# A change to a kernel

A Trainium2 kernel in raw Bass. Each change is traced through the code before it is run; then its result is given, and at the end why.

## The inputs

From the reference program:

~~~python
D_MODEL = 1024
BATCH = 1
SEQ = 512
DEPTH = 2
DEC_BATCH = 8
DEC_SEQ = 4
PAST_LEN = 2048
PAGE_SIZE = 128
HEAD_DIM = 64
EPS = 1e-6
ROPE_THETA = 10000.0
NEG_INF = -1e30
BIG = 1e9
FOX_HEADS = 8
FOX_WIDTH = FOX_HEADS * HEAD_DIM
FOX_QBLOCK = 128
FOX_GATE_BIAS = 4.0
POOL_WINDOWS = (2, 4, 8, 16)
POOL_GROUPS = len(POOL_WINDOWS)
POOL_WIDTH = D_MODEL - FOX_WIDTH
POOL_GROUP_CH = POOL_WIDTH // POOL_GROUPS
POOL_BUF = max(POOL_WINDOWS) - 1
AB_IN = 3 * FOX_WIDTH + FOX_HEADS + POOL_WIDTH
NSA_HEADS = D_MODEL // HEAD_DIM
NSA_KV_HEADS = 4
NSA_KV_WIDTH = NSA_KV_HEADS * HEAD_DIM
NSA_BRANCHES = 3
NSA_IN = NSA_HEADS * HEAD_DIM + 6 * NSA_KV_WIDTH + NSA_BRANCHES * NSA_HEADS
CMP_BLOCK = 32
CMP_STRIDE = 16
CMP_HIDDEN = 256
SEL_BLOCK = 64
SEL_TOPK = 16
WINDOW = 512
NSA_QBLOCK = 32
D_FF = ((8 * D_MODEL + 3 * 256 - 1) // (3 * 256)) * 256
N_AB = (DEPTH + 1) // 2
N_NSA = DEPTH // 2
kernel_name = 'fox_pool_nsa_adaln_decoder_step'
~~~

The reference program's inputs, by name, type and shape:

~~~text
x_prompt: float32 [1, 512, 1024]
x_sample: float32 [8, 4, 1024]
cache_fox_k: float32 [1, 160, 128, 8, 64]
cache_fox_v: float32 [1, 160, 128, 8, 64]
cache_fox_logf: float32 [1, 160, 128, 8]
state_pool: float32 [1, 8, 15, 512]
cache_nsa_kc: float32 [1, 160, 128, 4, 64]
cache_nsa_vc: float32 [1, 160, 128, 4, 64]
cache_nsa_ks: float32 [1, 160, 128, 4, 64]
cache_nsa_vs: float32 [1, 160, 128, 4, 64]
state_nsa_kw: float32 [1, 8, 512, 4, 64]
state_nsa_vw: float32 [1, 8, 512, 4, 64]
page_table: int32 [8, 16]
c_prompt: float32 [1, 1024]
c_sample: float32 [8, 1024]
w_mod: float32 [2, 1024, 6144]
b_mod: float32 [2, 6144]
norm_mix: float32 [2, 1024]
norm_ffn: float32 [2, 1024]
w_up: float32 [2, 1024, 5632]
w_down: float32 [2, 2816, 1024]
ab_w_in: float32 [1, 1024, 2056]
ab_b_fgate: float32 [1, 8]
ab_q_norm: float32 [1, 64]
ab_k_norm: float32 [1, 64]
ab_pool_map: float32 [1, 4, 128, 128]
ab_pool_scale: float32 [1, 512]
ab_w_out: float32 [1, 1024, 1024]
nsa_w_in: float32 [1, 1024, 2608]
nsa_b_gate: float32 [1, 48]
nsa_q_norm: float32 [1, 64]
nsa_k_norm: float32 [1, 3, 64]
nsa_cmp_pos_k: float32 [1, 32, 64]
nsa_cmp_w1_k: float32 [1, 2048, 256]
nsa_cmp_w2_k: float32 [1, 256, 64]
nsa_cmp_pos_v: float32 [1, 32, 64]
nsa_cmp_w1_v: float32 [1, 2048, 256]
nsa_cmp_w2_v: float32 [1, 256, 64]
nsa_w_out: float32 [1, 1024, 1024]
~~~

## The kernel

This version passes the check below. Parts that the changes do not touch are left out, as marked.

~~~python
from contextlib import ExitStack, contextmanager
import numpy as np
import concourse.bass as bass
from concourse import mybir
F32 = mybir.dt.float32
I32 = mybir.dt.int32
U32 = mybir.dt.uint32
F32R = mybir.dt.float32r
ALU = mybir.AluOpType
ACT = mybir.ActivationFunctionType
AX = mybir.AxisListType
ds = bass.ds
P = 128
D = 1024
KD = D // P
TP = 512
NB = 8
TS = 4
NS = NB * TS
NT = TP + NS
HALF = NT // 2
PT_TILES = TP // P
PAST = 2048
PAGE = 128
HD = 64
# ... lines 26 to 29 left out
FH = 8
DFF = 2816
KF = DFF // P
NSA_BR = 3
# ... lines 34 to 37 left out
NCMP_P = TP // STRIDE - 1
# ... lines 39 to 46 left out
FIRST = 94000
CONST = 6 * P + 2 * NT + 4 * RUN + PT_TILES * NCMP_P + 1 + NSEL + NS + 1
def meal_tile(tile):
    return tile[:, 0:512], tile[:, 512:].rearrange("p (s n) -> p s n", n=2048)
def take(engine, semaphore, value=1):
    engine.wait_ge(semaphore, value)
    engine.sem_clear(semaphore)
class Chain:
    def __init__(self, engine, semaphore):
        self.engine, self.semaphore = engine, semaphore
    def __call__(self, instruction):
        instruction.then_inc(self.semaphore, 1)
        self.engine.wait_ge(self.semaphore, 1)
        self.engine.sem_clear(self.semaphore)
class Kernel:
    def __init__(self, nc, ins, outs):
        self.nc, self.i, self.o = nc, ins, outs
        self.top = ExitStack()
        self.stages = 0
        self.ended = []
    @contextmanager
    def stage(self):
        nc = self.nc
        self.flush()
        self.stages += 1
        number = self.stages
        semaphores, made = ExitStack(), []
        with ExitStack() as held:
            def sb(name, shape, dt=F32):
                return held.enter_context(nc.sbuf_tensor(f"{name}_{number}", shape, dt))
            def sem(name):
                made.append(semaphores.enter_context(nc.semaphore(f"{name}_{number}")))
                return made[-1]
            yield sb, sem
        self.ended.append((semaphores, made))
    def flush(self):
        made = [s for _, m in self.ended for s in m]
# ... lines 84 to 97 left out
    def keep(self, name, shape, dt=F32):
        return self.top.enter_context(self.nc.sbuf_tensor(name, shape, dt))
    def setup(self, early_sem):
        nc, i = self.nc, self.i
        self.ps = self.top.enter_context(nc.psum_tensor("ps", [P, 8, 512], F32))
        ps = self.ps
# ... lines 104 to 108 left out
        self.ident, self.bd, self.rot, self.after, self.dmask = (part(P) for _ in range(5))
# ... lines 110 to 120 left out
        self.X = self.keep("X", [P, KD, NT])
        self.H = self.keep("H", [P, KD, NT])
# ... lines 123 to 127 left out
        self.root = self.beyond("Rfirst", [P, NT], EARLY - 4 * NT)[:, :]
# ... lines 129 to 131 left out
        X, VT, CT, CN = self.X, self.VT, self.CT, self.CN
        with self.stage() as (sb, sem):
# ... lines 134 to 137 left out
            silu, tr, xev, dc, vectors = sem("silu"), sem("tr"), sem("xev"), sem("dc"), sem("vectors")
            sums = {x: sem("x_" + x) for x in ("sq", "added")}
            root = dict(V=sb("V", [P, NT])[:, :], S=sb("S", [P, NT])[:, :], R=self.root, sem={x: sem("n_" + x) for x in ("ms", "v", "ln", "r")})
# ... lines 141 to 227 left out
    def beyond(self, name, shape, pad):
        with ExitStack() as held:
            if pad:
                held.enter_context(self.nc.sbuf_tensor(name + "_pad", [P, pad // 4], F32))
            return held.enter_context(self.nc.sbuf_tensor(name, shape, F32))
    def mod_work(self, name, sem, MR, W, rounds, banks):
        d = dict(rounds=rounds, banks=banks, slots=W.shape[1], W=W, MR=MR)
        d["full"] = [sem(f"{name}_full{n}") for n in range(d["slots"])]
        return d | {x: sem(f"{name}_{x}") for x in ("used", "rows", "turned", "added")}
# ... lines 237 to 266 left out
    def norm_tiles(self, sb, sem, l, which, spare, root=None):
        mod = self.mod
        if root is None:
            S, V, R = spare + [sb(x, [P, NT])[:, :] for x in ("S", "V", "R")[len(spare):]]
        else:
            S, V, R = None, None, root
        n = dict(V=V, R=R, S=S, A=sb("A", [P, KD, 9]), sem={x: sem("n_" + x) for x in self.NORM_SEMS})
        n["sh"] = mod[:, l, 24 * which:24 * which + 8, :]
        n["sc"] = mod[:, l, 24 * which + 8:24 * which + 16, :]
        n["gain"] = self.VT[:, 96 + 16 * which + 8 * l:96 + 16 * which + 8 * l + 8]
        return n
    SQUARES, SUM = 6, 7
    def square(self, act, n, k):
        if k >= 2:
            act.wait_ge(n["added"], k - 1)
        self.nc.scalar.activation(self.H[:, self.SQUARES if k else self.SUM, :], self.X[:, k, :], ACT.Square).then_inc(n["sq"], 1)
    def add_square(self, dve, link, n, k):
        dve.wait_ge(n["sq"], k + 1)
        link(self.nc.vector.tensor_tensor(self.H[:, self.SUM, :], self.H[:, self.SUM, :], self.H[:, self.SQUARES, :], ALU.add))
        dve.sem_inc(n["added"], 1)
    def root_act(self, act, n):
        nc, s = self.nc, n["sem"]
# ... lines 289 to 292 left out
    def root_pe(self, pe, n):
        for half in range(2):
            last = self.nc.tensor.matmul(self.ps[:, half, 0:HALF], self.ones, self.H[:, self.SUM, half * HALF:(half + 1) * HALF], start=True, stop=True)
        last.then_inc(n["sem"]["ms"], 1)
    def root_dve(self, dve, link, n, meanwhile):
        s, V = n["sem"], n["V"]
        dve.wait_ge(s["ms"], 1)
        link(self.nc.vector.tensor_scalar(V.rearrange("p (h n) -> p h n", h=2), self.ps[:, 0:2, 0:HALF], 1.0 / D, EPS, ALU.mult, ALU.add))
        dve.sem_inc(s["v"], 1)
# ... lines 302 to 308 stand in the diff
        act.wait_ge(s["decode"], 1)
        nc.scalar.copy(XH[:, :, TP:NT], H[:, :, TP:NT]).then_inc(s["x_high"], 1)
        for k in range(KD):
            act.wait_ge(s["h"], k + 1)
# ... lines 313 to 318 stand in the diff
    def norm_pe(self, pe, n, meal=None):
        for q in range(meal[1], meal[2]) if meal else ():
            self.mod_bite(pe, meal[0], q)
        if n["V"] is not None:
            self.root_pe(pe, n)
# ... lines 324 to 328 left out
    def norm_dve(self, dve, link, n, XH, XL, cut_first, meal=None):
        nc, ps, X, H, s = self.nc, self.ps, self.X, self.H, n["sem"]
# ... lines 331 to 343 left out
        def low(k):
            dve.wait_ge(s["x_high"], k + 2)
            nc.vector.scalar_tensor_tensor(XL[:, k, 0:TP], H[:, k, 0:TP], sh[:, k, 0:1], XH[:, k, 0:TP].bitcast(F32),
                                           ALU.add, ALU.subtract).then_inc(s["x_cut"], 1)
        for k in range(KD):
            nc.vector.scalar_tensor_tensor(H[:, k, 0:TP], X[:, k, 0:TP], A[:, k, 0:1], R[:, 0:TP], ALU.mult, ALU.mult).then_inc(s["h"], 1)
            if k == 0:
                dve.wait_ge(s["x_high"], 1)
                nc.vector.tensor_tensor(XL[:, :, TP:NT], H[:, :, TP:NT], XH[:, :, TP:NT].bitcast(F32), ALU.subtract).then_inc(s["x_cut"], 1)
# ... lines 353 to 357 left out
    def split(self, link, hi, lo, values):
        link(self.nc.vector.tensor_copy(hi, values))
        return self.nc.vector.tensor_tensor(lo, values, hi.bitcast(F32), ALU.subtract)
    def product(self, banks, w_hi, w_lo, x_hi, x_lo, first, last):
        for w, x, start, stop in ((w_hi, x_hi, first, False), (w_hi, x_lo, False, False), (w_lo, x_hi, False, last)):
# ... lines 363 to 369 stand in the diff
        raw_slots = 2 if K == KD else 1
# ... lines 371 to 377 stand in the diff
            free = [sem(f"w_free{s}") for s in range(raw_slots)]
            cut = [sem(f"w_cut{s}") for s in range(2)]
            used = [sem(f"w_used{s}") for s in range(2)]
            done = [sem(f"mm_done{m}") for m in range(2)]
            pfree = [sem(f"ps_free{m}") for m in range(2)]
            dc, x_high, x_cut, slices = sem("dc"), sem("x_high"), sem("x_cut"), sem("w_slices")
            GROUPS = [range(a, min(a + 4, KL)) for a in range(0, KL, 4)]
            if beside:
                beside.tiles(sb, sem, n_)
            sums = {x: sem("x_" + x) for x in ("new", "sq", "added")} if squares else None
            with nc.Block() as block:
                @block.sync
                def _(sp):
                    def load(j, part):
                        s = part % raw_slots
                        sp.dma_start(RAW[:, s, :, :], w[part * KL * P:(part + 1) * KL * P, ds(j * 256, 256)]
                                     .rearrange("(k p) n -> p k n", p=P)).then_inc(full[s], 16)
                    for s in range(raw_slots):
                        sp.sem_inc(free[s], 1)
# ... lines 397 to 419 left out
                            pe.wait_ge(n_["sem"]["x_cut"], k + 2)
# ... lines 421 to 463 left out
                def _(act):
# ... lines 465 to 468 left out
                    for k in range(0 if norm or made else K):
                        nc.scalar.copy(XH[:, k, :], x[:, k, :]).then_inc(x_high, 1)
                    for j in range(blocks):
                        for m in range(2 if residual is None else 0):
                            take(act, done[m])
                            if m == 1:
                                act.sem_inc(used[1], 1)
                            nc.scalar.copy(out[:, 2 * j + m, :].rearrange("p (h n) -> p h n", h=2),
                                           ps[:, 2 * m:2 * m + 2, 0:HALF]).then_inc(pfree[m], 1)
                        for m in range(2 if squares else 0):
                            act.wait_ge(sums["new"], 2 * j + m + 1)
                            self.square(act, sums, 2 * j + m)
                        if beside:
                            beside.scalar(act, j)
# ... lines 483 to 488 stand in the diff
                            dve.wait_ge(first[1], 16)
                        else:
                            take(dve, full[0], 16)
                        for ks in GROUPS:
# ... lines 493 to 498 stand in the diff
                        s = part % raw_slots
                        take(dve, full[s], 16)
                        take(dve, used[part])
                        link(self.split(link, WH[:, part, :, :], WL[:, part, :, :], RAW[:, s, :, :]))
                        dve.sem_inc(cut[part], 1)
                        dve.sem_inc(free[s], 1)
                    def add_block(c):
                        X, l, g = self.X, *residual
                        for m in range(2):
                            take(dve, done[m])
                            if m == 1:
                                dve.sem_inc(used[1], 1)
                            chunk = 2 * c + m
                            if squares and chunk >= 2:
                                self.add_square(dve, link, sums, chunk - 1)
                            gate = self.mod[:, l, ds(chunk + g, 1), 0:1].rearrange("p a b -> p (a b)")
                            gate_s = self.mod[:, l, ds(chunk + g, 1), 1:9].rearrange("p a b -> p (a b)")
                            for a, b, bank in ((0, HALF, 0), (HALF, TP, 1)):
                                xc = X[:, ds(chunk, 1), a:b].rearrange("p a n -> p (a n)")
                                nc.vector.scalar_tensor_tensor(xc, ps[:, 2 * m + bank, 0:b - a], gate, xc, ALU.mult, ALU.add)
                            link(nc.vector.tensor_tensor(tmp[:, :].rearrange("p (b t) -> p b t", b=NB),
                                                         ps[:, 2 * m + 1, TP - HALF:HALF].rearrange("p (b t) -> p b t", b=NB),
                                                         gate_s.unsqueeze(2).to_broadcast([P, NB, TS]), ALU.mult))
                            xs = X[:, ds(chunk, 1), TP:NT].rearrange("p a n -> p (a n)")
                            link(nc.vector.tensor_tensor(xs, xs, tmp[:, :], ALU.add))
                            dve.sem_inc(pfree[m], 1)
                            if squares:
# ... lines 526 to 531 stand in the diff
                            add_block(c)
                        if beside:
                            beside.vector(dve, link, c)
                    dve.sem_inc(used[1], 1)
                    if norm:
# ... lines 537 to 663 stand in the diff
            Y = sb("Y", [P, 5, D])
            tr, ev, st = sem("tr"), sem("ev"), sem("y_stored")
            with nc.Block() as block:
                @block.tensor
                def _(pe):
# ... lines 669 to 678 left out
                def _(dve):
                    for t in range(5):
                        w = P if t < 4 else NS
                        for half in range(2):
                            dve.wait_ge(tr, 2 * t + half + 1)
                            nc.vector.tensor_copy(Y[0:w, t, half * 512:(half + 1) * 512], ps[0:w, (2 * t + half) % 8, :]).then_inc(ev, 1)
# ... lines 685 to 688 left out
                        sp.dma_start(self.o["y_prompt"][0, t * P:(t + 1) * P, :], Y[:, t, :]).then_inc(st, 16)
                    sp.wait_ge(ev, 10)
                    sp.dma_start(self.o["y_sample"].rearrange("b t d -> (b t) d"), Y[0:NS, 4, :]).then_inc(st, 16)
                    sp.wait_ge(st, 80)
def newton(nc, link, r, v, t):
# ... lines 694 to 699 stand in the diff
        self.sums = PT[:, 9, :]
        self.XF, self.L, self.A, self.M = (PT[0:FH, n, :] for n in (10, 11, 12, 13))
        self.G = PT[:, 14:16, :].rearrange("p c n -> p (c n)")[:, 0:NB * PAGE].rearrange("p (b t) -> p b t", b=NB)
    def tiles(self, sb, sem, norm):
        self.norm = norm["sem"]
# ... lines 705 to 709 left out
    def load(self, sp):
        sp.dma_start(self.WF[:, :, :], self.k.i["ab_w_in"][:, 2048:2056].rearrange("(k p) n -> p k n", p=P)).then_inc(self.w_in, 16)
        sp.dma_start(self.FB[:, :], self.k.i["ab_b_fgate"].rearrange("o (h x) -> (o h) x", x=1)).then_inc(self.w_in, 16)
# ... lines 713 to 723 left out
        nc, ps, k_ = self.k.nc, self.k.ps, self.k
# ... lines 725 to 747 left out
        nc, ps = self.k.nc, self.k.ps
# ... lines 749 to 757 left out
    def vector(self, dve, link, j):
        nc, ps, k = self.k.nc, self.k.ps, self.k
        XF, A, L, M, NC, EP, G, TOT, LT = self.XF, self.A, self.L, self.M, self.NC, self.EP, self.G, self.TOT, self.LT
# ... lines 761 to 798 left out
class Gates:
    M = NSA_BR * 16
    def __init__(self, kernel, GT, GB):
        self.k, self.GT, self.GB = kernel, GT, GB
    def tiles(self, sb, sem, norm):
        self.norm = norm["sem"]
        self.WG, self.BG, self.G, self.DG = sb("WG", [P, KD, self.M]), sb("BG", [self.M, 1]), sb("G", [self.M, NT]), sb("DGt", [self.M, self.M, NS])
        self.w_in, self.nb, self.pre, self.ex, self.g, self.tr, self.mm = (sem("bg_" + n) for n in ("w_in", "nb", "pre", "ex", "g", "tr", "mm"))
    def load(self, sp):
        sp.dma_start(self.WG[:, :, :], self.k.i["nsa_w_in"][:, 2560:2560 + self.M].rearrange("(k p) n -> p k n", p=P)).then_inc(self.w_in, 16)
        sp.dma_start(self.BG[:, :], self.k.i["nsa_b_gate"].rearrange("o (h x) -> (o h) x", x=1)).then_inc(self.w_in, 16)
# ... lines 810 to 813 left out
    def tensor(self, pe, j):
        nc, ps, M = self.k.nc, self.k.ps, self.M
# ... lines 816 to 823 left out
        if j == 4:
# ... lines 825 to 829 left out
            flat = self.DG[:, :, :].rearrange("p c n -> p (c n)")
# ... lines 831 to 839 left out
    def vector(self, dve, link, j):
        nc, ps, M, G = self.k.nc, self.k.ps, self.M, self.G
# ... lines 842 to 851 left out
        if j == 5:
            dve.wait_ge(self.tr, 1)
            link(nc.vector.tensor_copy(self.GT[:, :, :], ps[:, 7, 0:PT_TILES * M].rearrange("p (t c) -> p t c", c=M)))
            first = self.GT[:, 0, :].rearrange("p (h r) -> p h r", r=NSA_BR)[:, :, 0]
# ... lines 856 to 858 left out
class Mixers(Kernel):
    def head_norm(self, PT, tiles, rope, loads=None, meal=None):
        nc, ps, CT = self.nc, self.ps, self.CT
# ... lines 862 to 866 left out
        with self.stage() as (sb, sem):
            SQ = sb("SQ", [P, RING, NT])
            V, R, T = sb("V", [P, NT]), sb("R", [P, NT]), sb("T", [P, NT])
            SUM, SPREAD, SAME = sb("SUM", [P, J, 32]), sb("SPREAD", [P, J, P]), sb("SAMEh", [P, 32])
            if rope:
                ROT, TA, TB = sb("ROT", [P, len(gains), P]), sb("TA", [P, 3, NT]), sb("TB", [P, 2, NT])
            made, sq, summed, v, ln, r, root, turned, b_done, rows, spread, scaled, added, dc = (sem("hn_" + n) for n in (
# ... lines 874 to 876 left out
            def halves(x):
                return x.rearrange("p (h n) -> p h n", h=2)
            with nc.Block() as block:
# ... lines 880 to 896 left out
                def _(pe):
                    def sums(j):
# ... lines 899 to 989 left out
    def to_tokens(self, PT, first, n, TOK, ring):
        nc, ps = self.nc, self.ps
        with self.stage() as (sb, sem):
# ... lines 993 to 998 left out
            def copy(engine, start):
                for u in range(start, len(units), 2):
                    t, q = units[u]
                    w = P if t < 4 else NS
                    engine.wait_ge(tr, u + 1)
                    dst, src = TOK[0:w, t, q * 512:(q + 1) * 512], ps[0:w, u % ring, :]
                    if start == 0:
                        nc.scalar.copy(dst, src).then_inc(ev[0], 1)
                    else:
                        nc.vector.tensor_copy(dst, src).then_inc(ev[1], 1)
# ... lines 1009 to 1024 left out
    def store_tokens(self, sp, TOK, stores, st):
        o, count = self.o, 0
        for name, c, width, row in stores:
            sp.dma_start(o[name + "_p"][0, 0].rearrange("(t p) h d -> p t (h d)", p=P), TOK[:, 0:4, c:c + width]).then_inc(st, 16)
            rows = o[name + "_s"][0].rearrange("b t h d -> b t (h d)")
# ... lines 1030 to 1037 left out
        nc, ps, i, o, H = self.nc, self.ps, self.i, self.o, self.H
# ... lines 1039 to 1135 left out
class PastAttention:
    R, PAGES, QUARTERS, SLOTS, BY_SP, FIRST = FH * TS, PAST // PAGE, 4, 7, 2, 5
    S, TURN, OUT, STATS = 4, 5, 6, 7
    SPREAD, SUM, NEW = 128, 129, 192
    def __init__(self, kernel, sb, sem, PT, TOK, NC, EP, first, stored, valued):
        R = self.R
        self.rows_free = ((stored, 64), (valued, 1))
        self.rows = TOK[:, 0:PT_TILES, :].rearrange("p t c -> p (t c)").rearrange("p (s a f) -> p s a f", s=2, a=self.QUARTERS)
        self.k, self.PT, self.NC, self.EP, self.first = kernel, PT, NC, EP, first
# ... lines 1145 to 1152 left out
        self.LEAST, self.ROW, self.W = sb("LEAST", [1, R]), sb("ROW", [1, P]), sb("W", [P, 3])
# ... lines 1154 to 1156 left out
        self.sp_full, self.pool_full = ([sem(f"fd_{n}_full{s}") for s in range(self.SLOTS)] for n in ("sp", "pool"))
        self.used, self.queries, self.scores, self.maxima, self.probs = (sem("fd_" + n) for n in ("used", "queries", "scores", "maxima", "probs"))
        self.turned, self.turned_out, self.new_turned, self.new_out, self.pv, self.o_out, self.o_turned, self.heads_out = (sem("fd_" + n) for n in (
            "turned", "turned_out", "new_turned", "new_out", "pv", "o_out", "o_turned", "heads_out"))
        self.m_turned, self.row_ready, self.row_exp, self.spread, self.weighed, self.summed, self.share_read, self.dc = (sem("fd_" + n) for n in (
            "m_turned", "row_ready", "row_exp", "spread", "weighed", "summed", "share_read", "dc"))
# ... lines 1163 to 1169 left out
    def load(self, engine, parity, k):
        kind, b, n = self.groups[k]
        if k >= self.SLOTS:
            engine.wait_ge(self.used, k - self.SLOTS + 1)
        elif k >= self.FIRST:
            for signal, value in self.rows_free:
                engine.wait_ge(signal, value)
        pages = self.k.i["cache_fox_k"] if kind == "k" else self.k.i["cache_fox_v"][0].rearrange("n t h d -> n t (h d)")
        for a in range(parity, self.QUARTERS, 2):
            at = b * self.PAGES + self.PER * a + n
            page = engine.value_load(self.k.pages[0:1, at:at + 1], min_val=0, max_val=self.k.n_pages - 1)
            engine.dma_start(self.slot(k)[:, a, :], pages[ds(page, 1), :, :].rearrange("a p f -> p (a f)")).then_inc(
                (self.pool_full if parity and k >= self.BY_SP else self.sp_full)[k % self.SLOTS], 16)
    def sp(self, sp, store):
        at = CONST + self.PAGES * self.R
# ... lines 1185 to 1211 left out
        nc, ps, R, PER, QUARTERS = self.k.nc, self.k.ps, self.R, self.PER, self.QUARTERS
        S, TURN, OUT, STATS = self.S, self.TURN, self.OUT, self.STATS
# ... lines 1214 to 1302 left out
        nc, ps = self.k.nc, self.k.ps
# ... lines 1304 to 1338 left out
        nc, ps, H, R = self.k.nc, self.k.ps, self.k.H, self.R
        QUARTERS, PT, QBA, SAME, NM, RS, SN, ROW, LEAST, W, O = self.QUARTERS, self.PT, self.QBA, self.SAME, self.NM, self.RS, self.SN, self.ROW, self.LEAST, self.W, self.O
        link = Chain(dve, self.dc)
# ... lines 1342 to 1415 left out
    def prompt_tiles(self, sb, sem, n_units, key_slots, fixed=None):
        T = dict(QS=sb("QS", [P, 4, TP], F32R), P3=sb("P3", [P, 4, TP]), PTB=sb("PTB", [P, 3, PT_TILES, P]),
                 NM=sb("NM", [P, n_units]), RC=sb("RC", [P, 2, PT_TILES]), O=sb("O", [P, 2, PT_TILES, P]), T=sb("T", [P, 2, PT_TILES, HD]),
                 PC=sb("PC", [P, 3, P]))
# ... lines 1420 to 1424 left out
    def prompt_attention(self, T, sems, groups, heads, keysets, outs, setup_dve, store, beside=None, values_act=None):
        nc, ps = self.nc, self.ps
# ... lines 1427 to 1439 left out
        place = {n: s for s, (kind, n) in enumerate(items) if kind == "unit"}
        out_place = {c: s for s, (kind, c) in enumerate(items) if kind == "out"}
        made = [sum(1 for kind, _ in items[:s] if kind) for s in range(len(items) + 1)]
# ... lines 1443 to 1453 left out
        for k, K in enumerate(keysets):
# ... lines 1455 to 1507 left out
                            pe.wait_ge(sems["added"], adds[done])
# ... lines 1509 to 1589 left out
                link = Chain(dve, sems["dc"])
# ... lines 1591 to 1629 left out
                            link(nc.vector.tensor_tensor(share, share, G["gate"], ALU.mult))
# ... lines 1631 to 1636 left out
                                dve.wait_ge(sems["added"], adds[g] - 2)
# ... lines 1638 to 1657 left out
                            pool.wait_ge(sems["added"], summed)
# ... lines 1659 to 1671 left out
                            pool.wait_ge(sems["added"], summed)
# ... lines 1673 to 1675 left out
                        nc.gpsimd.tensor_tensor(dst, dst, T2[:, adds[g] % 2, :, :], ALU.add).then_inc(sems["added"], 1)
# ... lines 1677 to 1681 left out
        nc, H = self.nc, self.H
# ... lines 1683 to 1733 left out
        keep = 512 - TS
# ... lines 1735 to 1742 left out
        nc, ps = self.nc, self.ps
# ... lines 1744 to 1836 left out
            dve.sem_inc(s["gh"], 1)
    def cmp_out(self, pe, s, c, v, n):
        nc, ps = self.nc, self.ps
# ... lines 1840 to 1854 left out
        nc, ps, n = self.nc, self.ps, TP // STRIDE
# ... lines 1856 to 1891 left out
        nc, H = self.nc, self.H
# ... lines 1893 to 1930 left out
        nc, ps, i = self.nc, self.ps, self.i
# ... lines 1932 to 1940 left out
        order = {job: n for n, job in enumerate(jobs)}
# ... lines 1942 to 1948 left out
        RAW = KS[:, :, :, :].rearrange("p s n f -> p s (n f)")
# ... lines 1950 to 2158 left out
        nc, ps, i, H = self.nc, self.ps, self.i, self.H
# ... lines 2160 to 2554 left out
    half = HD // 2
# ... lines 2556 to 2615 left out
~~~

## The check

Each version is built for the chip and then run in the instruction-level simulator with its race detector on. The run must end, and the outputs must be finite and agree with the reference within bounds. A version can fail by a data race, a semaphore race, a deadlock, NaN or inf, wrong values, a read of memory that it has not written, or a refusal by the build. The simulator fills memory that was never written with NaN and refuses most reads of bytes that still belong to an earlier tile.

## Change 1, to the kernel above

~~~diff
--- before.py
+++ after.py
@@ -302,7 +302,7 @@
         meanwhile()
         dve.wait_ge(s["r"], 1)
         newton(self.nc, link, n["R"], V, n["S"])
-    def norm_act(self, act, n, XH, keep, meal=None):
+    def norm_act(self, act, n, XH, keep, meal=None, between={}):
         nc, H, s = self.nc, self.H, n["sem"]
         if n["V"] is not None:
             self.root_act(act, n)
@@ -313,6 +313,8 @@
             nc.scalar.activation(XH[:, k, 0:TP], H[:, k, 0:TP], ACT.Identity, bias=n["sh"][:, k, 0:1]).then_inc(s["x_high"], 1)
             if meal and k == 1 and meal[3] == KD:
                 self.mod_rows(act, meal[0], meal[3] // KD - 1)
+            if k in between:
+                between[k]()
         for k in range(KD if keep else 0):
             act.wait_ge(s["x_cut"], k + 2)
             nc.scalar.activation(H[:, k, 0:TP], H[:, k, 0:TP], ACT.Identity, bias=n["sh"][:, k, 0:1]).then_inc(s["kept"], 1)
@@ -363,7 +365,7 @@
             for n in range(2):
                 mm = self.nc.tensor.matmul(self.ps[:, banks + n, 0:HALF], w, x[:, n * HALF:(n + 1) * HALF], start=start, stop=stop)
         return mm
-    def linear(self, name, w, K, blocks, x=None, out=None, residual=None, norm=None, first=None, meal=None, more=None, beside=None, squares=False, root=None):
+    def linear(self, name, w, K, blocks, x=None, out=None, residual=None, norm=None, first=None, meal=None, more=None, beside=None, squares=False, root=None, into=None):
         nc, ps = self.nc, self.ps
         KL = K // 2
         made = isinstance(x, tuple)
@@ -371,7 +373,8 @@
         with self.stage() as (sb, sem):
             RAW = sb("RAW" + name, [P, raw_slots, KL, 256])
             WH, WL = sb("WH" + name, [P, 2, KL, 256], F32R), sb("WL" + name, [P, 2, KL, 256], F32R)
-            XH, XL = x if made else (sb("XH" + name, [P, K, NT], F32R), sb("XL" + name, [P, K, NT], F32R))
+            XH = x[0] if made else sb("XH" + name, [P, K, NT], F32R)
+            XL = x[1] if made else sb("XL" + name, [P, K, NT], F32R) if into is None else into
             tmp = sb("tmp" + name, [P, NS])
             n_ = self.norm_tiles(sb, sem, *norm, [out[:, 2 * blocks - x, :] for x in (1, 2, 3)], root) if norm else None
             full = [sem(f"w_full{s}") for s in range(raw_slots)]
@@ -483,6 +486,10 @@
                 @block.vector
                 def _(dve):
                     link = Chain(dve, dc)
+                    def cut_x(ks):
+                        for k in ks:
+                            dve.wait_ge(x_high, k + 1)
+                            nc.vector.tensor_tensor(XL[:, k, :], x[:, k, :], XH[:, k, :].bitcast(F32), ALU.subtract).then_inc(x_cut, 1)
                     def cut_first():
                         raw = first[0] if first else RAW[:, 0, :, :]
                         if first:
@@ -493,6 +500,8 @@
                             k = slice(ks[0], ks[-1] + 1)
                             link(self.split(link, WH[:, 0, k, :], WL[:, 0, k, :], raw[:, k, :]))
                             dve.sem_inc(slices, 1)
+                            if into is not None:
+                                cut_x(ks)
                         if not first:
                             dve.sem_inc(free[0], 1)
                     def cut_weights(part):
@@ -526,6 +535,8 @@
                                 dve.sem_inc(sums["new"], 1)
                     def round_(c, more):
                         cut_weights(1)
+                        if into is not None and c == 0:
+                            cut_x(range(KL, K))
                         if more:
                             cut_weights(0)
                         if residual is not None:
@@ -537,127 +548,132 @@
                         self.norm_dve(dve, link, n_, XH, XL, cut_first, meal)
                     else:
                         cut_first()
-                    for k in range(0 if norm or made else K):
-                        dve.wait_ge(x_high, k + 1)
-                        nc.vector.tensor_tensor(XL[:, k, :], x[:, k, :], XH[:, k, :].bitcast(F32), ALU.subtract).then_inc(x_cut, 1)
+                    if not (norm or made) and into is None:
+                        cut_x(range(K))
                     for c in range(blocks):
                         round_(c, c + 1 < blocks)
                     if squares:
                         self.add_square(dve, link, sums, KD - 1)
     def swiglu(self, l, meal=None, more=None):
         nc, ps, H = self.nc, self.ps, self.H
-        up = self.i["w_up"][l].rearrange("(k p) (u n) -> p k u n", p=P, u=2)
+        up = self.i["w_up"][l].rearrange("(k p) (u n) -> p u k n", p=P, u=2)
         down = self.i["w_down"][l]
-        with self.stage() as (sb_a, sem_a):
-            GH, GL = sb_a("GH", [P, KF, NT], F32R), sb_a("GL", [P, KF, NT], F32R)
+        with self.stage() as (_, sem_a):
             DOWN = H[:, :, :].rearrange("p k n -> p (k n)")[:, 0:KF // 2 * 256].rearrange("p (k n) -> p k n", k=KF // 2)
             down_in = sem_a("down_in")
             with self.stage() as (sb, sem):
-                RAW, WH, WL = sb("RAWup", [P, 2, KD, P]), sb("WHup", [P, 2, KD, P], F32R), sb("WLup", [P, 2, KD, P], F32R)
+                G = sb("G", [P, KF, NT])
+                SG = sb("SG", [P, NT])[:, :]
+                n_ = self.norm_tiles(sb, sem, l, 1, [SG])
+                E, S = sb("Eup", [P, 3, HALF])[:, :, :], sb("Sup", [P, 4, 4 * P])[:, :, :]
+                TH, TL = sb("THup", [P, 3, 4, HALF], F32R)[:, :, :, :], sb("TLup", [P, 3, 4, HALF], F32R)[:, :, :, :]
+                WH, WL = sb("WHup", [P, 8, 4, P], F32R)[:, :, :, :], sb("WLup", [P, 8, 4, P], F32R)[:, :, :, :]
                 XH, XL = sb("XHup", [P, KD, NT], F32R), sb("XLup", [P, KD, NT], F32R)
-                SG = sb("SG", [P, NT])
-                n_ = self.norm_tiles(sb, sem, l, 1, [SG[:, :]])
-                full = [sem(f"up_w_full{u}") for u in range(2)]
-                free = [sem(f"up_w_free{u}") for u in range(2)]
-                cut = [sem(f"up_w_cut{u}") for u in range(2)]
-                w_used = sem("up_w_used")
-                gate_done = [sem(f"gate_done{s}") for s in range(2)]
-                up_done = [sem(f"up_done{s}") for s in range(2)]
-                silu_done, silu_used, dc = sem("silu_done"), sem("silu_used"), sem("dc")
-                used = [sem(f"pair_used{s}") for s in range(2)]
+                seven = Seven(self, sem, "up", WH, WL, S, E, XH, XL, TH, TL,
+                              [G[:, a:a + 4, :].rearrange("p c n -> p (c n)") for a in (KF - 4, KF - 8)])
+                silu, used = sem("up_silu"), seven.used
                 with nc.Block() as block:
                     @block.sync
                     def _(sp):
-                        def load(c, u):
-                            sp.dma_start(RAW[:, u, :, :], up[:, :, u, ds(c * P, P)]).then_inc(full[u], 16)
                         for u in range(2):
-                            load(0, u)
+                            seven.load(sp, u, up)
                         if more:
                             more(sp)
-                        with sp.Fori(1, KF) as c:
-                            for u in range(2):
-                                take(sp, free[u])
-                                load(c, u)
+                        for u in range(2, KF):
+                            seven.load(sp, u, up)
+                        sp.wait_ge(seven.cut, seven.read(KF - 1))
                         sp.dma_start(DOWN, down[0:KF // 2 * P, 0:256].rearrange("(k p) n -> p k n", p=P)).then_inc(down_in, 16)
                     @block.tensor
                     def _(pe):
-                        def chunk(s, u, k):
-                            return self.product(4 * s + 2 * u, WH[:, u, k, :], WL[:, u, k, :], XH[:, k, :], XL[:, k, :], k == 0, k == KD - 1)
-                        def pair(s):
-                            take(pe, used[s])
-                            for u, done in ((0, gate_done), (1, up_done)):
-                                take(pe, cut[u])
-                                for k in range(KD):
-                                    last = chunk(s, u, k)
-                                last.then_inc(done[s], 1)
                         self.norm_pe(pe, n_, meal)
-                        take(pe, used[0])
-                        for u in range(2):
-                            take(pe, cut[u])
+                        pe.wait_ge(seven.cut, 1)
                         for k in range(KD):
                             pe.wait_ge(n_["sem"]["x_cut"], k + 2)
-                            for u, done in ((0, gate_done), (1, up_done)):
-                                last = chunk(0, u, k)
-                                if k == KD - 1:
-                                    last.then_inc(done[0], 1)
+                            last = seven.eight(0, k)
                             if k == 3:
                                 self.norm_turn(pe, meal)
-                        pair(1)
-                        with pe.Fori(1, KF // 2) as j:
-                            for s in range(2):
-                                pair(s)
+                        last.then_inc(seven.done, 1)
+                        if meal:
+                            pe.wait_ge(meal[0]["added"], 1)
+                        pe.wait_ge(seven.cut, 2)
+                        for k in range(KD):
+                            last = seven.eight(1, k, (0,))
+                        last.then_inc(seven.done, 1)
+                        for k in range(KD):
+                            last = seven.eight(1, k, (1,))
+                        last.then_inc(seven.done, 1)
+                        for u in range(2, KF):
+                            seven.products(pe, u)
                     @block.scalar
                     def _(act):
-                        act.sem_inc(silu_used, 1)
-                        self.norm_act(act, n_, XH, False, meal)
-                        with act.Fori(0, KF // 2) as j:
-                            for s in range(2):
-                                take(act, gate_done[s])
-                                act.sem_inc(w_used, 1)
-                                take(act, silu_used)
-                                nc.scalar.activation(SG[:, :].rearrange("p (h n) -> p h n", h=2), ps[:, 4 * s:4 * s + 2, 0:HALF],
-                                                     ACT.Silu).then_inc(silu_done, 1)
+                        def gate(u):
+                            if u < 2:
+                                act.wait_ge(seven.done, 1 + u)
+                                if u == 1:
+                                    act.wait_ge(used, 1)
+                                nc.scalar.activation(SG.rearrange("p (h n) -> p h n", h=2), ps[:, 4 * u:4 * u + 2, 0:HALF], ACT.Silu).then_inc(silu, 1)
+                            else:
+                                act.wait_ge(seven.sums, 3 * (u - 1))
+                                nc.scalar.activation(SG, SG, ACT.Silu).then_inc(silu, 1)
+                        self.norm_act(act, n_, XH, True, meal, {2: lambda: seven.high_eight(act, 0), 5: lambda: seven.high_eight(act, 1)})
+                        gate(0)
+                        seven.high_sums_of_x(act, (0, 1))
+                        seven.high_first(act, 2)
+                        seven.high_mid(act, 2)
+                        seven.high_sums_of_x(act, (2, 3))
+                        gate(1)
+                        seven.high_end(act, 2)
+                        for u in range(2, KF):
+                            seven.high_last(act, u)
+                            seven.keep_first(act, u)
+                            if u + 1 < KF:
+                                seven.high_first(act, u + 1)
+                            seven.keep_rest(act, u)
+                            if u + 1 < KF:
+                                seven.high_mid(act, u + 1)
+                                seven.high_end(act, u + 1)
+                            gate(u)
                     @block.vector
                     def _(dve):
-                        link = Chain(dve, dc)
-                        def cut_weights(u):
-                            take(dve, full[u], 16)
-                            if u == 0:
-                                take(dve, w_used)
-                            link(self.split(link, WH[:, u, :, :], WL[:, u, :, :], RAW[:, u, :, :]))
-                            dve.sem_inc(cut[u], 1)
-                            dve.sem_inc(free[u], 1)
+                        link = Chain(dve, seven.dc)
                         def cut_first():
-                            for u in range(2):
-                                take(dve, full[u], 16)
-                                link(self.split(link, WH[:, u, :, :], WL[:, u, :, :], RAW[:, u, :, :]))
-                                dve.sem_inc(cut[u], 1)
-                                dve.sem_inc(free[u], 1)
-                        def pair(c, s):
-                            gh, gl = (g[:, ds(c, 1), :].rearrange("p a n -> p (a n)") for g in (GH, GL))
-                            take(dve, silu_done)
-                            halves = SG[:, :].rearrange("p (h n) -> p h n", h=2)
-                            link(nc.vector.tensor_tensor(halves, halves, ps[:, 4 * s + 2:4 * s + 4, 0:HALF], ALU.mult))
-                            dve.sem_inc(used[s], 1)
-                            link(self.split(link, gh, gl, SG[:, :]))
-                            dve.sem_inc(silu_used, 1)
-                        def round_(j, more):
-                            for s in range(2):
-                                if s == 0 or more:
-                                    cut_weights(0)
-                                take(dve, up_done[s])
-                                if s == 0 or more:
-                                    cut_weights(1)
-                                pair(2 * j + s, s)
-                        dve.sem_inc(used[0], 1)
+                            seven.cut_eight(dve, link)
+                        def up_times_gate(u):
+                            dve.wait_ge(silu, u + 1)
+                            if u < 2:
+                                dve.wait_ge(seven.done, 1 if u == 0 else 3)
+                                nc.vector.tensor_tensor(G[:, u, :].rearrange("p (h n) -> p h n", h=2), SG.rearrange("p (h n) -> p h n", h=2),
+                                                        ps[:, 4 * u + 2:4 * u + 4, 0:HALF], ALU.mult).then_inc(used, 1)
+                            else:
+                                dve.wait_ge(seven.done, seven.after(u, 6))
+                                nc.vector.tensor_tensor(G[:, u, HALF:NT], SG[:, HALF:NT], G[:, u, HALF:NT], ALU.mult)
+                                nc.vector.tensor_tensor(G[:, u, 0:HALF], SG[:, 0:HALF], ps[:, 4 * (u % 2), 0:HALF], ALU.mult).then_inc(used, 1)
                         self.norm_dve(dve, link, n_, XH, XL, cut_first, meal)
-                        if meal:
-                            dve.wait_ge(meal[0]["added"], 1)
-                        dve.sem_inc(used[1], 1)
-                        with dve.Fori(0, KF // 2 - 1) as j:
-                            round_(j, True)
-                        round_(KF // 2 - 1, False)
-            self.linear("dn", down, KF, 4, (GH, GL), residual=(l, 40), first=(DOWN, down_in), squares=(l == 0))
+                        seven.low_eight(dve)
+                        seven.sums_of_x(dve, link, n_["sem"]["kept"])
+                        up_times_gate(0)
+                        seven.low_sums_of_x(dve, (0, 1))
+                        seven.sums_of_w(dve, link, 2)
+                        seven.low_first(dve, 2)
+                        seven.low_mid(dve, 2)
+                        seven.low_sums_of_x(dve, (2, 3))
+                        seven.low_end(dve, 2)
+                        for u in range(2, KF):
+                            up_times_gate(u - 1)
+                            if u + 1 < KF:
+                                seven.sums_of_w(dve, link, u + 1)
+                            seven.low_last(dve, u)
+                            if u + 1 < KF:
+                                seven.low_first(dve, u + 1)
+                                seven.low_mid(dve, u + 1)
+                            seven.add_right(dve, u, SG[:, HALF:NT], G[:, u, HALF:NT])
+                            if u + 1 < KF:
+                                seven.low_end(dve, u + 1)
+                            seven.add_left(dve, u, SG[:, 0:HALF])
+                        up_times_gate(KF - 1)
+            with self.stage() as (sb, _):
+                GL = sb("GL", [P, KF, NT], F32R)
+                self.linear("dn", down, KF, 4, G, residual=(l, 40), first=(DOWN, down_in), squares=(l == 0), into=GL)
     def finish(self):
         nc, ps, X = self.nc, self.ps, self.X
         with self.stage() as (sb, sem):
@@ -694,6 +710,175 @@
     link(nc.vector.tensor_tensor(t, r, r, ALU.mult))
     link(nc.vector.scalar_tensor_tensor(t, t, -0.5, v, ALU.mult, ALU.mult))
     link(nc.vector.scalar_tensor_tensor(r, t, 1.5, r, ALU.add, ALU.mult))
+class Seven:
+    A11, A12, S1, A22, S2, S4, S3 = range(7)
+    PLACES = 4, 7, 5, 6
+    def __init__(self, kernel, sem, name, WH, WL, S, E, XH, XL, TH, TL, slots):
+        self.k, self.nc, self.ps = kernel, kernel.nc, kernel.ps
+        self.WH, self.WL, self.S, self.E, self.XH, self.XL, self.TH, self.TL = WH, WL, S, E, XH, XL, TH, TL
+        H = kernel.H[:, :, :].rearrange("p k n -> p (k n)")
+        self.slots = [x[:, 0:2048].rearrange("p (u k n) -> p u k n", u=2, k=KD) for x in slots + [H[:, 0:2048], H[:, 2048:4096]]]
+        self.full = [sem(f"{name}_w_full{s}") for s in range(2)]
+        self.high, self.cut, self.summed, self.done, self.kept, self.sums, self.used, self.x_sums, self.x_high, self.x_cut, self.dc = (
+            sem(f"{name}_{x}") for x in ("w_high", "w_cut", "w_summed", "done", "kept", "sums", "used", "x_sums", "x_sums_high", "x_sums_cut", "dc"))
+    def raw(self, u):
+        return self.slots[u % 2 + (2 if u >= 4 else 0)]
+    def after(self, u, i):
+        return 3 + 7 * (u - 2) + i + 1
+    def half(self, X, k, h):
+        return X[:, 4 * k:4 * k + 4, h * HALF:(h + 1) * HALF]
+    def load(self, sp, u, w):
+        if u in (4, 5):
+            sp.wait_ge(self.x_cut, 4)
+        if u >= 2:
+            sp.wait_ge(self.cut, self.read(u - 2))
+        for a in range(2):
+            sp.dma_start(self.raw(u)[:, a, :, :], w[:, a, :, u * P:(u + 1) * P]).then_inc(self.full[u % 2], 16)
+    def read(self, u):
+        return u + 1 if u < 2 else 4 * u - 2
+    def raw_there(self, engine, u):
+        engine.wait_ge(self.full[u % 2], 32 * (u // 2 + 1))
+    def eight(self, u, k, rows=(0, 1)):
+        for a in rows:
+            place = 2 * a + k // 4 if u == 0 else self.PLACES[2 * a + k // 4]
+            last = self.k.product(4 * u + 2 * a, self.WH[:, place, k % 4, :], self.WL[:, place, k % 4, :], self.XH[:, k, :], self.XL[:, k, :],
+                                  k == 0, k == KD - 1)
+        return last
+    def operand(self, X, T, i):
+        return (self.half(X, 0, 0), T[:, 0], T[:, 1], self.half(X, 1, 1), T[:, 2], self.half(X, 1, 0), self.half(X, 0, 1))[i]
+    def products(self, pe, u):
+        bank = 4 * (u % 2)
+        order = ((self.A11, 0, True), (self.S1, 2, True), (self.S2, 0, False), (self.S4, 2, False), (self.S3, 0, False), (self.A12, 1, True), (self.A22, 0, False))
+        for i, (w, b, start) in enumerate(order):
+            if i == 0:
+                pe.wait_ge(self.used, u - 1)
+            if i in (0, 1, 3, 5):
+                pe.wait_ge(self.cut, 2 + 4 * (u - 2) + (1, 2, 0, 3, 0, 4)[i])
+            if i in (2, 3, 4):
+                pe.wait_ge(self.kept, 3 * (u - 2) + i - 1)
+            if i == 6:
+                pe.wait_ge(self.sums, 3 * (u - 2) + 2)
+            if u == 2 and i in (1, 2, 4, 6):
+                pe.wait_ge(self.x_cut, (0, 1, 2, 0, 3, 0, 4)[i])
+            xh, xl = self.operand(self.XH, self.TH, i), self.operand(self.XL, self.TL, i)
+            for k in range(4):
+                for n, (wt, x) in enumerate(((self.WH, xh), (self.WH, xl), (self.WL, xh))):
+                    last = self.nc.tensor.matmul(self.ps[:, bank + b, 0:HALF], wt[:, w, k, :], x[:, k, :], start=start and k == 0 and n == 0,
+                                                 stop=k == 3 and n == 2, skip_group_check=True)
+            last.then_inc(self.done, 1)
+    def eighth(self, W, a):
+        return (W[:, 4:8:3] if a == 0 else W[:, 5:7]).rearrange("p s k n -> p s (k n)")
+    def raw_parts(self, u, a):
+        return self.raw(u)[:, a].rearrange("p (s k) n -> p s (k n)", s=2)
+    def cut_eight(self, dve, link):
+        self.raw_there(dve, 0)
+        for a in range(2):
+            link(self.nc.vector.tensor_copy(self.WH[:, 2 * a:2 * a + 2].rearrange("p s k n -> p s (k n)"), self.raw_parts(0, a)))
+            link(self.nc.vector.tensor_tensor(self.WL[:, 2 * a:2 * a + 2].rearrange("p s k n -> p s (k n)"), self.raw_parts(0, a),
+                                              self.WH[:, 2 * a:2 * a + 2].rearrange("p s k n -> p s (k n)").bitcast(F32), ALU.subtract))
+        dve.sem_inc(self.cut, 1)
+    def high_eight(self, act, a):
+        if a == 0:
+            self.raw_there(act, 1)
+        self.nc.scalar.copy(self.eighth(self.WH, a), self.raw_parts(1, a)).then_inc(self.high, 1)
+    def low_eight(self, dve):
+        for a in range(2):
+            dve.wait_ge(self.high, a + 1)
+            last = self.nc.vector.tensor_tensor(self.eighth(self.WL, a), self.raw_parts(1, a), self.eighth(self.WH, a).bitcast(F32), ALU.subtract)
+        last.then_inc(self.cut, 1)
+    def x_sum(self, t):
+        return self.half(self.k.H, *((0, 0), (1, 1), (0, 1), (1, 0))[t])
+    def x_part(self, X, T, t):
+        return T[:, t] if t < 3 else self.half(X, 0, 1)
+    def sums_of_x(self, dve, link, kept):
+        t1, t2, t3, t4 = (self.x_sum(t) for t in range(4))
+        v = self.nc.vector
+        dve.wait_ge(kept, 4)
+        link(v.tensor_tensor(t1, t3, t1, ALU.subtract))
+        dve.sem_inc(self.x_sums, 1)
+        dve.wait_ge(kept, KD)
+        link(v.tensor_tensor(t3, t2, t3, ALU.subtract))
+        link(v.tensor_tensor(t2, t2, t1, ALU.subtract))
+        dve.sem_inc(self.x_sums, 1)
+        v.tensor_tensor(t4, t4, t2, ALU.subtract).then_inc(self.x_sums, 1)
+    def high_sums_of_x(self, act, which):
+        for t in which:
+            act.wait_ge(self.x_sums, (1, 2, 3, 3)[t])
+            if t == 3:
+                act.wait_ge(self.done, 3)
+            self.nc.scalar.copy(self.x_part(self.XH, self.TH, t), self.x_sum(t)).then_inc(self.x_high, 1)
+    def low_sums_of_x(self, dve, which):
+        for t in which:
+            dve.wait_ge(self.x_high, t + 1)
+            self.nc.vector.tensor_tensor(self.x_part(self.XL, self.TL, t), self.x_sum(t), self.x_part(self.XH, self.TH, t).bitcast(F32),
+                                         ALU.subtract).then_inc(self.x_cut, 1)
+    def block(self, u, a, k):
+        return self.raw(u)[:, a, 4 * k:4 * k + 4].rearrange("p k n -> p (k n)")
+    def sums_of_w(self, dve, link, u):
+        S, v = self.S, self.nc.vector
+        self.raw_there(dve, u)
+        if u > 2:
+            dve.wait_ge(self.cut, self.read(u - 1) - 1)
+        v.tensor_tensor(S[:, 3], self.block(u, 0, 0), self.block(u, 1, 0), ALU.subtract)
+        link(v.tensor_tensor(S[:, 0], self.block(u, 1, 0), self.block(u, 1, 1), ALU.add))
+        link(v.tensor_tensor(S[:, 1], S[:, 0], self.block(u, 0, 0), ALU.subtract))
+        v.tensor_tensor(S[:, 2], self.block(u, 0, 1), S[:, 1], ALU.subtract).then_inc(self.summed, 1)
+    def flat(self, W, at):
+        return W[:, at].rearrange("p s k n -> p s (k n)")
+    FIRST, MID, END, LAST = slice(0, 1), slice(2, 5, 2), slice(5, 7), slice(1, 4, 2)
+    def last_raw(self, u):
+        return self.raw(u)[:, :, 4:8].rearrange("p a k n -> p a (k n)")
+    def free_of(self, u, i):
+        return self.after(u - 1, i) if u > 2 else (1, None, 2, None, 3, None, 1)[i]
+    def high_first(self, act, u):
+        self.raw_there(act, u)
+        act.wait_ge(self.done, self.free_of(u, 0))
+        self.nc.scalar.copy(self.WH[:, self.A11].rearrange("p k n -> p (k n)"), self.block(u, 0, 0)).then_inc(self.high, 1)
+    def high_mid(self, act, u):
+        act.wait_ge(self.summed, u - 1)
+        act.wait_ge(self.done, self.free_of(u, 2))
+        self.nc.scalar.copy(self.flat(self.WH, self.MID), self.S[:, 0:2]).then_inc(self.high, 1)
+    def high_end(self, act, u):
+        act.wait_ge(self.done, self.free_of(u, 4))
+        self.nc.scalar.copy(self.flat(self.WH, self.END), self.S[:, 2:4]).then_inc(self.high, 1)
+    def high_last(self, act, u):
+        act.wait_ge(self.done, self.free_of(u, 6))
+        self.nc.scalar.copy(self.flat(self.WH, self.LAST), self.last_raw(u)).then_inc(self.high, 1)
+    def low_first(self, dve, u):
+        dve.wait_ge(self.high, 2 + 4 * (u - 2) + 1)
+        self.nc.vector.tensor_tensor(self.WL[:, self.A11].rearrange("p k n -> p (k n)"), self.block(u, 0, 0),
+                                     self.WH[:, self.A11].rearrange("p k n -> p (k n)").bitcast(F32), ALU.subtract).then_inc(self.cut, 1)
+    def low_mid(self, dve, u):
+        dve.wait_ge(self.high, 2 + 4 * (u - 2) + 2)
+        self.nc.vector.tensor_tensor(self.flat(self.WL, self.MID), self.S[:, 0:2], self.flat(self.WH, self.MID).bitcast(F32), ALU.subtract).then_inc(self.cut, 1)
+    def low_end(self, dve, u):
+        dve.wait_ge(self.high, 2 + 4 * (u - 2) + 3)
+        self.nc.vector.tensor_tensor(self.flat(self.WL, self.END), self.S[:, 2:4], self.flat(self.WH, self.END).bitcast(F32), ALU.subtract).then_inc(self.cut, 1)
+    def low_last(self, dve, u):
+        dve.wait_ge(self.high, 2 + 4 * (u - 2) + 4)
+        self.nc.vector.tensor_tensor(self.flat(self.WL, self.LAST), self.last_raw(u), self.flat(self.WH, self.LAST).bitcast(F32), ALU.subtract).then_inc(self.cut, 1)
+    def bank(self, u, b):
+        return self.ps[:, 4 * (u % 2) + b, 0:HALF]
+    def keep_first(self, act, u):
+        act.wait_ge(self.done, self.after(u, 0))
+        if u > 2:
+            act.wait_ge(self.sums, 3 * (u - 2))
+        self.nc.scalar.copy(self.E[:, 0], self.bank(u, 0)).then_inc(self.kept, 1)
+    def keep_rest(self, act, u):
+        act.wait_ge(self.done, self.after(u, 1))
+        self.nc.scalar.copy(self.E[:, 1], self.bank(u, 2)).then_inc(self.kept, 1)
+        act.wait_ge(self.done, self.after(u, 2))
+        self.nc.scalar.copy(self.E[:, 2], self.bank(u, 0)).then_inc(self.kept, 1)
+    def add_right(self, dve, u, upper, lower):
+        dve.wait_ge(self.kept, 3 * (u - 2) + 3)
+        dve.wait_ge(self.done, self.after(u, 3))
+        dve.wait_ge(self.used, u)
+        self.nc.vector.tensor_tensor(upper, self.E[:, 2], self.bank(u, 2), ALU.add).then_inc(self.sums, 1)
+        dve.wait_ge(self.done, self.after(u, 4))
+        self.nc.vector.tensor_tensor(lower, self.E[:, 1], self.bank(u, 0), ALU.add).then_inc(self.sums, 1)
+    def add_left(self, dve, u, upper):
+        dve.wait_ge(self.done, self.after(u, 5))
+        self.nc.vector.tensor_tensor(upper, self.E[:, 0], self.bank(u, 1), ALU.add).then_inc(self.sums, 1)
 class Forget:
     def __init__(self, kernel, PT, NC, EP):
         self.k, self.PT, self.NC, self.EP = kernel, PT, NC, EP
~~~

### Trace

1. The diff, hunk by hunk.
 - `norm_act` gains `between`, callables run after given k.
 - `linear` gains `into`. With it XL is a tile made by the caller, and `cut_x` writes `XL = x - XH` per k, interleaved with the weight cut.
 - `swiglu` is rewritten. The `up` view becomes `p u k n`. New tiles are G, SG, E, S, TH, TL, WH, WL, XH, XL. Semaphores come from `Seven`, and PSUM banks are 0-3 for even u and 4-7 for odd u.
 - Then GL is made in a fresh stage and `linear("dn", ..., G, into=GL)` runs after G's stage has closed.
 - `Seven` is a seven-product block scheme for chunks 2..21; chunks 0 and 1 use eight.

2. Algebra. With rows gate/up and k halves, `sums_of_w` gives S1=A21+A22, S2=S1-A11, S4=A12-S2, S3=A11-A21. `sums_of_x` gives T1=B12-B11, T3=B22-B12, T2=B22-T1, T4=B21-T2. Bank b+0 holds P1, saved to E0. It then adds S2·T2, saved to E2, then S3·T3, then A22·T4. Bank b+2 holds S1·T1, saved to E1, then adds S4·B22. Bank b+1 holds A12·B21.
 Upper right is E2+bank2 = C12. Lower right is E1+bank0 = C22, taken before A22·T4. Upper left is E0+bank1 = C11. Lower left is bank0 = C21, and the plus sign fits T4=B21-T2. `operand` index 6 is `half(X, 0, 1)`, where `x_part` puts T4. The values agree.

3. Weight places. For u=0 the place is 2a+k//4. For u=1 `PLACES` 4,7,5,6 meets `W[:, 4:8:3]` (4,7) and `5:7`. For u≥2 MID is 2,4 (S1,S2), END is 5,6 (S4,S3) and LAST is 1,3 (A12,A22); these match `range(7)` and the row order of S. `free_of(2, .)`: place 0 needs done 1; place 4 was read by row 0 of chunk 1, done 2; places 5,6 by row 1, done 3; places 1,3 done 1. For u>2 `after(u-1, i)` waits for the last product using each pair: S2 (i=2), S3 (i=4), A22 (i=6). Closed.

4. Counts. `cut`: 1, 2, then four per chunk in order first, mid, end, last. `read(21)=82`, and the total is 2+4·20=82. `high` runs in the same order: ACT does first, mid, end of 2, then last(2), first(3) and so on. `done`: 3, then seven per chunk; `after(2,0)=4`. `full`: two DMAs of 16 each, so 32 per load; u=2 waits 64. Can load 4 meet a wait for 64 early? Load 4 needs `cut` 6, which follows both raw waits for chunk 2. Closed.

5. First trips, for a cycle. DVE's `low_eight` needs high 1,2; ACT gives them inside `norm_act` at k=2 and 5, waiting only for a load. `sums_of_x` needs kept 4 and 8, which follow `x_cut`, already given by `norm_dve`. `up_times_gate(0)` needs silu 1, then done 1, from PE's `eight(0)`.
 ACT goes on with T1,T2, `high_first(2)`, and `high_mid(2)` (summed 1, done 2). DVE reaches `sums_of_w(2)` before `low_mid`, so summed arrives. ACT's T4 copy waits done 3, which PE reaches without chunk 2. `gate(1)` needs used 1, already given. `high_end(2)` and `low_end(2)` follow.

6. Trip u=2. PE i=0 needs used 1 and cut 3, giving done 4. ACT `keep_first` gives kept 1, then `high_first(3)`. PE i=1 (cut 4, x_cut 1) gives done 5; i=2 needs kept 1; i=3 kept 2, cut 5; i=4 kept 3; i=5 cut 6 from `low_last(2)`. DVE reaches `low_last(2)` after `up_times_gate(1)`. `low_mid(3)` needs ACT after `keep_rest(2)`, which needs done 6; available. `high_end(3)` needs done 8, which does not depend on `add_right`. PE i=6 needs sums 2 from `add_right`, which comes before `low_end(3)`. Sums 3 then frees `gate(2)`, and DVE's next trip waits silu 3. No cycle. The last trip drops the u+1 work symmetrically.

7. PSUM collisions. The Trainium skill's PSUM page makes any two engines on one bank and quadrant at once an error, so each read is paired with PE. E0 reads bank 0 while PE writes bank 2; i=2 waits kept. E1 reads bank 2 during i=2; i=3 waits kept 2. E2 reads bank 0 during i=3; i=4 waits. DVE reads bank 2 during i=4, bank 0 during i=5 (i=6 waits sums), bank 1 during i=6. Chunk u's start waits used u-1, the final read of chunk u-2. `gate(1)` reads banks 4,5 after done 3, when PE has finished 6,7. Chunk 1 waits `meal[0]["added"]`, as DVE did before. Closed.

8. Accumulation bits. A later product passes `start=False` into bank 0, whose bits A11 set. The same page says a stop mark has no effect on them and a start clears only its own bank, so the sum continues. `skip_group_check` is an argument whose definition is not printed.

9. Reuse. E0 of u+1 waits sums of u, so all three E reads are over. SG's right half waits used u. S is rewritten after `read(u-1) - 1`, the end cut. DVE reads back G's right half after silu, and ACT waited for sums, so the same-engine read after write has a semaphore path. Raw slots 0,1 are G rows 18-21 and 14-17, used only for u≤3. Slots 2,3 in H wait x_cut 4. DOWN waits cut 82.

10. G after its stage. Does `linear` read a released tile? G is the first tensor of the inner stage and the outer holds no SBUF; GL is the first of the following stage with the same shape. On a stack allocator GL lies on G's exact bytes, and RAW, WH, WL and XH follow after it. `beyond` likewise returns a tensor whose context has closed. ACT copies `x[:, k, :]` to XH, then `dve.wait_ge(x_high, k + 1)` orders the in-place subtract. It is elementwise on identical addresses, so no unread element is overwritten. G is fully written by `up_times_gate(0..21)`.

11. `x_cut` in the down product: groups k=0..10 in `cut_first`, then 11..21 after `cut_weights(1)`. That cut needs only a load and used[1], given at the start, so even a PE waiting for all x_cut first would get it. PE's own waits on this path are left out.

12. Space. New inner stage in bytes: G 47872, SG/V/R 6528, A 288, E 3264, S 8192, TH+TL 26112, WH+WL 32768, XH+XL 34816; total 159840. The old one held 161952. In the down stage GL and XH replace GH and GL, equal size. Operands: each DVE instruction has at most one PSUM input, and no DMA touches PSUM.

13. Weighing. Counts, banks and algebra close. The riskiest access is the read of G after release with GL on its bytes, closed by the x_high wait and the equal placement. Remaining doubt lies in the omitted PE waits and the stepped slices. The forecast is a pass.

Verdict before the run: it passes the check (chance of passing: 77 in 100).

### Result

The version passed the check. It also gave the right result on a Trainium2 chip.

## Why change 1 passed

A near version failed with a data race:

~~~text
RaceCondition: Single-core race (core 0)
WRITE(G_13) without proper synchronization with prior op READ(G_13) which is DVE instruction #491, but this WRITE is only synchronized with DVE instructions through #487. The current op is SDMA packets on HWDGE queue of SP (qSPDynamicHW) engines 0,1,2,3,4,5,6,7,8,9,10,11,12,13,14,15 (#240 on engine 0).
Prior Instruction I-12085 : DVE TensorTensor wait:S[up_w_high_13]>=1 out=[dt.float32r@WLup_13_set+2048:[[4096, 128], [1536, 2], [1, 512]]] in=[dt.float32@G_13_set+7616:[[11968, 128], [1, 1024]], dt.float32@WHup_13_set+2048:[[4096, 128], [1536, 2], [1, 512]]] op=AluOpType.subtract 
[cut]
~~~

From that version to this one (the hunks that bear on the fault; 6 others are left out):

~~~diff
--- before.py
+++ after.py
@@ -720,6 +720,6 @@
         self.slots = [x[:, 0:2048].rearrange("p (u k n) -> p u k n", u=2, k=KD) for x in slots + [H[:, 0:2048], H[:, 2048:4096]]]
         self.full = [sem(f"{name}_w_full{s}") for s in range(2)]
-        self.free, self.high, self.cut, self.summed, self.done, self.kept, self.sums, self.used, self.x_sums, self.x_high, self.x_cut, self.dc = (
-            sem(f"{name}_{x}") for x in ("w_free", "w_high", "w_cut", "w_summed", "done", "kept", "sums", "used", "x_sums", "x_sums_high", "x_sums_cut", "dc"))
+        self.high, self.cut, self.summed, self.done, self.kept, self.sums, self.used, self.x_sums, self.x_high, self.x_cut, self.dc = (
+            sem(f"{name}_{x}") for x in ("w_high", "w_cut", "w_summed", "done", "kept", "sums", "used", "x_sums", "x_sums_high", "x_sums_cut", "dc"))
     def raw(self, u):
         return self.slots[u % 2 + (2 if u >= 4 else 0)]
@@ -731,8 +731,10 @@
         if u in (4, 5):
             sp.wait_ge(self.x_cut, 4)
-        elif u >= 2:
-            sp.wait_ge(self.free, u - 1)
+        if u >= 2:
+            sp.wait_ge(self.cut, self.read(u - 2))
         for a in range(2):
             sp.dma_start(self.raw(u)[:, a, :, :], w[:, a, :, u * P:(u + 1) * P]).then_inc(self.full[u % 2], 16)
+    def read(self, u):
+        return u + 1 if u < 2 else 4 * u - 2
     def raw_there(self, engine, u):
         engine.wait_ge(self.full[u % 2], 32 * (u // 2 + 1))
@@ -786,5 +787,4 @@
             last = self.nc.vector.tensor_tensor(self.eighth(self.WL, a), self.raw_parts(1, a), self.eighth(self.WH, a).bitcast(F32), ALU.subtract)
         last.then_inc(self.cut, 1)
-        dve.sem_inc(self.free, 1)
     def x_sum(self, t):
         return self.half(self.k.H, *((0, 0), (1, 1), (0, 1), (1, 0))[t])
~~~

The place most easily broken is the refill of the raw slots inside G. Slot 1 is G rows 14 to 17, and `low_eight` reads chunk 1 from it.

The near run shows the fault. DVE #491 is the `low_eight` subtract with a = 0: it writes WL at +2048 with step 1536 (places 4 and 7) and reads G at +7616 = 14 × 544. An SP DMA then wrote G, synchronized only through #487. The message names no chunk, but the write is `load(3)`: only chunks 1 and 3 use slot 1, and #491 reads chunk 1 from it. In that version it waited for `free` at 2, and `low_eight` gave one of the two by a separate `dve.sem_inc(self.free, 1)`; the line that gave the other is not printed. The Trainium skill's PSUM page gives the rule: a sequencer-only increment can fire once earlier work is dispatched, before it completes.

The passing version waits `sp.wait_ge(self.cut, self.read(u - 2))`. For u = 3, `read(1)` = 2, and count 2 comes from `last.then_inc(self.cut, 1)` on the second, later `low_eight` subtract of the same strict-FIFO queue. Count 1 is also sound, because `cut_eight` increments only after `link` has waited. From chunk 2 on every `cut` increment rides on its subtract, so `read(u)` = 4u − 2 is the count of chunk u's last reader.

The trace in hindsight. The forecast was right. Step 4 comes nearest to deciding it: `read(21)=82`, 2 + 4·20 = 82, and load 4 waiting for `cut` 6 all recount. It did not trace `load(3)` against `low_eight`, nor ask whether each count rides on the reading instruction, which is what failed in the near version. Step 13 instead put the risk on G and GL sharing bytes. Step 10 rests on a guessed stack allocator; step 11 on left-out PE waits and loads; step 5 on left-out parts of `norm_dve`; step 8 on the unprinted `skip_group_check`. The pass, in the simulator and on the chip, settles those doubts for this version.

To carry over. When a DMA refills a buffer that a compute engine reads, check that the count it waits for is incremented by the last reading instruction itself or a later compute instruction of the same engine, or after a completion wait or an explicit drain, and not by a bare `sem_inc` that follows the read.
